# A change to a kernel

A Trainium2 kernel in Tile for eight cores. Each change is traced through the code before it is run; then its result is given, and at the end why.

## The reference

~~~python
import jax, jax.numpy as jnp
from jax import lax
import numpy as np
D_MODEL = 2048
BATCH = 1
SEQ = 512
DEPTH = 1
CHUNK = 64
QUERY_BLOCK = 128
D_MIX = D_MODEL
SB_WIDTH = D_MIX // 2
SB_HEADS = 8
SB_HEAD_DIM = SB_WIDTH // SB_HEADS
GLA_VALUE_WIDTH = D_MIX - SB_WIDTH
GLA_HEADS = 4
GLA_KEY_WIDTH = GLA_VALUE_WIDTH // 2
GLA_HEAD_K = GLA_KEY_WIDTH // GLA_HEADS
GLA_HEAD_V = GLA_VALUE_WIDTH // GLA_HEADS
GLA_GATE_RANK = 16
GLA_GATE_TAU = 16.0
NORM_EPS = 1e-6
SPLIT_SIZES = (SB_WIDTH, SB_WIDTH, SB_WIDTH, SB_WIDTH,
               GLA_KEY_WIDTH, GLA_KEY_WIDTH, GLA_VALUE_WIDTH,
               GLA_VALUE_WIDTH, GLA_GATE_RANK)
IN_WIDTH = sum(SPLIT_SIZES)
kernel_name = "hybrid_stickbreaking_gla_block"
def rms_norm(x, gain):
    xf = x.astype(jnp.float32)
    y = xf * lax.rsqrt(jnp.mean(xf * xf, axis=-1, keepdims=True) + NORM_EPS)
    return (y * gain.astype(jnp.float32)).astype(x.dtype)
def to_heads(t, n_heads):
    b, s, w = t.shape
    return t.reshape(b, s, n_heads, w // n_heads).transpose(0, 2, 1, 3)
def from_heads(t):
    b, h, s, d = t.shape
    return t.transpose(0, 2, 1, 3).reshape(b, s, h * d)
def stick_breaking_attention(q, k, v):
    _, _, s_len, d = q.shape
    scale = d ** -0.5
    outs = []
    for i in range(s_len // QUERY_BLOCK):
        start = i * QUERY_BLOCK
        end = start + QUERY_BLOCK
        qb = q[:, :, start:end].astype(jnp.float32)
        kb = k[:, :, :end].astype(jnp.float32)
        vb = v[:, :, :end].astype(jnp.float32)
        z = jnp.einsum('bhqd,bhkd->bhqk', qb, kb) * scale
        t_idx = start + jnp.arange(QUERY_BLOCK)[:, None]
        s_idx = jnp.arange(end)[None, :]
        mask = s_idx < t_idx
        log_fail = jnp.where(mask, jax.nn.log_sigmoid(-z), 0.0)
        later = lax.cumsum(log_fail, axis=3, reverse=True) - log_fail
        w = jnp.where(mask, jnp.exp(jax.nn.log_sigmoid(z) + later), 0.0)
        outs.append(jnp.einsum('bhqk,bhkd->bhqd', w, vb))
    return jnp.concatenate(outs, axis=2).astype(v.dtype)
def gated_linear_attention(q, k, v, log_alpha):
    b, h, s_len, dk = q.shape
    dv = v.shape[-1]
    n_c = s_len // CHUNK
    qf = (q.astype(jnp.float32) * dk ** -0.5).reshape(b, h, n_c, CHUNK, dk)
    kf = k.astype(jnp.float32).reshape(b, h, n_c, CHUNK, dk)
    vf = v.astype(jnp.float32).reshape(b, h, n_c, CHUNK, dv)
    cum = jnp.cumsum(log_alpha.astype(jnp.float32).reshape(b, h, n_c, CHUNK, dk), axis=3)
    q_dec = qf * jnp.exp(cum)
    k_inv = kf * jnp.exp(-cum)
    scores = jnp.einsum('bhncd,bhned->bhnce', q_dec, k_inv)
    causal = jnp.arange(CHUNK)[None, :] <= jnp.arange(CHUNK)[:, None]
    scores = jnp.where(causal, scores, 0.0)
    o_intra = jnp.einsum('bhnce,bhnev->bhncv', scores, vf)
    cum_last = cum[:, :, :, -1:, :]
    kv = jnp.einsum('bhncd,bhncv->bhndv', kf * jnp.exp(cum_last - cum), vf)
    chunk_decay = jnp.exp(cum_last[:, :, :, 0, :])
    def step(state, inp):
        dec, kv_c = inp
        return dec[..., None] * state + kv_c, state
    init = jnp.zeros((b, h, dk, dv), jnp.float32)
    _, states = lax.scan(step, init, (jnp.moveaxis(chunk_decay, 2, 0), jnp.moveaxis(kv, 2, 0)))
    states = jnp.moveaxis(states, 0, 2)
    o_inter = jnp.einsum('bhncd,bhndv->bhncv', q_dec, states)
    return (o_intra + o_inter).reshape(b, h, s_len, dv).astype(v.dtype)
def setup_float32(seed: int = 0) -> dict:
    key = jax.random.key(0)
    ks = jax.random.split(key, 11)
    f32 = jnp.float32
    x = jax.random.normal(ks[0], (BATCH, SEQ, D_MODEL), f32)
    norm_gain = 1.0 + 0.02 * jax.random.normal(ks[1], (DEPTH, D_MODEL), f32)
    w_in = jax.random.normal(ks[2], (DEPTH, D_MODEL, IN_WIDTH), f32) * D_MODEL ** -0.5
    sb_q_gain = 1.0 + 0.02 * jax.random.normal(ks[3], (DEPTH, SB_HEAD_DIM), f32)
    sb_k_gain = 1.0 + 0.02 * jax.random.normal(ks[4], (DEPTH, SB_HEAD_DIM), f32)
    sb_o_gain = 1.0 + 0.02 * jax.random.normal(ks[5], (DEPTH, SB_WIDTH), f32)
    gla_w_alpha = jax.random.normal(ks[6], (DEPTH, GLA_GATE_RANK, GLA_KEY_WIDTH), f32) * GLA_GATE_RANK ** -0.5
    gla_b_alpha = 0.1 * jax.random.normal(ks[7], (DEPTH, GLA_KEY_WIDTH), f32)
    gla_o_gain = 1.0 + 0.02 * jax.random.normal(ks[8], (DEPTH, GLA_VALUE_WIDTH), f32)
    w_out = jax.random.normal(ks[9], (DEPTH, D_MIX, D_MODEL), f32) * (0.5 * D_MIX ** -0.5)
    return {"x": x, "norm_gain": norm_gain, "w_in": w_in, "sb_q_gain": sb_q_gain,
            "sb_k_gain": sb_k_gain, "sb_o_gain": sb_o_gain, "gla_w_alpha": gla_w_alpha,
            "gla_b_alpha": gla_b_alpha, "gla_o_gain": gla_o_gain, "w_out": w_out}
def reference_float32(x, norm_gain, w_in, sb_q_gain, sb_k_gain, sb_o_gain, gla_w_alpha,
              gla_b_alpha, gla_o_gain, w_out):
    offsets = np.cumsum(SPLIT_SIZES)[:-1].tolist()
    for layer in range(DEPTH):
        h = rms_norm(x, norm_gain[layer])
        proj = jnp.einsum('bsd,de->bse', h, w_in[layer])
        (sb_q, sb_k, sb_v, sb_g, gl_q, gl_k, gl_v, gl_g, gl_lr) = jnp.split(proj, offsets, axis=-1)
        q = rms_norm(to_heads(sb_q, SB_HEADS), sb_q_gain[layer])
        k = rms_norm(to_heads(sb_k, SB_HEADS), sb_k_gain[layer])
        v = to_heads(sb_v, SB_HEADS)
        a_out = stick_breaking_attention(q, k, v)
        a_out = rms_norm(a_out, sb_o_gain[layer].reshape(SB_HEADS, 1, SB_HEAD_DIM))
        a_out = from_heads(a_out) * jax.nn.silu(sb_g)
        gate_logits = jnp.einsum('bsr,rk->bsk', gl_lr, gla_w_alpha[layer]) + gla_b_alpha[layer]
        log_alpha = jax.nn.log_sigmoid(gate_logits.astype(jnp.float32)) / GLA_GATE_TAU
        b_out = gated_linear_attention(to_heads(gl_q, GLA_HEADS), to_heads(gl_k, GLA_HEADS),
                                       to_heads(gl_v, GLA_HEADS), to_heads(log_alpha, GLA_HEADS))
        b_out = rms_norm(b_out, gla_o_gain[layer].reshape(GLA_HEADS, 1, GLA_HEAD_V))
        b_out = from_heads(b_out) * jax.nn.silu(gl_g)
        mixed = jnp.concatenate([a_out, b_out], axis=-1)
        x = x + jnp.einsum('bse,ed->bsd', mixed, w_out[layer]).astype(x.dtype)
    return x
_drawn_inputs = setup_float32
def setup_float32(seed=0):
    import zlib
    import numpy as np
    out = dict(_drawn_inputs(seed))
    spreads = {}
    factors = {'norm_gain': 5.157,
     'sb_q_gain': 8.0,
     'sb_k_gain': 8.0,
     'sb_o_gain': 8.0,
     'gla_b_alpha': 6.373,
     'gla_o_gain': 8.0}
    for name, (base, spread) in spreads.items():
        noise = np.random.default_rng([zlib.crc32(name.encode()), seed]).standard_normal(out[name].shape)
        drawn = base * np.exp(spread * noise) if base else spread * noise
        out[name] = __import__('jax').numpy.asarray(drawn.astype(out[name].dtype))
    for name, factor in factors.items():
        out[name] = (out[name] * factor).astype(out[name].dtype)
    return out
def setup_inputs():
    return {k: jnp.asarray(v).astype(jnp.bfloat16) for k, v in setup_float32(0).items()}
def reference(**inputs):
    out = reference_float32(**{k: v.astype(jnp.float32) for k, v in inputs.items()})
    return jax.tree.map(lambda v: v.astype(jnp.bfloat16), out)
~~~

## The kernel

This version passes the check below.

~~~python
from concourse import mybir, bass
from concourse.libnrt import PhysicalAddress, get_dma_mask_from_physical, logical_to_physical_core_id
BF = mybir.dt.bfloat16
FH = mybir.dt.float16
F32 = mybir.dt.float32
AF = mybir.ActivationFunctionType
OP = mybir.AluOpType
NODE = 128
CH = [(0, 0, 256), (0, 256, 512), (1, 0, 256), (1, 256, 512)]
NSEM = 10 + 2 * len(CH)
EPS = 1e-6
def input_shard_spec():
    return {"x": (None, "hbm", None), "w_out": (None, None, ("core_a", "core_b"))}
def inst(i):
    return getattr(i, "ins", i)
def phys_table(nid):
    return [logical_to_physical_core_id(l, nid, trn_type="TRN2") for l in range(NODE)]
def arms(tc, engines=(mybir.EngineType.Pool,)):
    same = phys_table(0) == phys_table(1)
    for arm in tc.SwitchCoreId(list(engines), n=NODE if same else 4 * NODE):
        tab = phys_table(arm.node_id_4 & 1)
        me = arm.pa.phys
        lg = tab.index(me)
        rank = lg % 8
        base = lg - rank
        yield rank, me, [tab[base + r] for r in range(8)]
def mask_to(me, dst, n, skip=0):
    full = get_dma_mask_from_physical(me, dst)
    es = [e for e in range(16) if full >> e & 1][skip:skip + n]
    assert len(es) == n
    return sum(1 << e for e in es)
def xfer(me, dst, n, src, dap, sem, skip=0):
    pa = PhysicalAddress.from_phys(dst)
    return bass.RemoteDMATransfer(
        dma_engine_mask=mask_to(me, dst, n, skip), srcs=[src],
        dsts=[bass.Dst(dap, rid=pa.rid, pnc=pa.pnc, write_sem=sem.sem)],
        alu_op=bass.HOSTGEN_ALU_COPY)
def kernel(tc, ins, outs):
    nc = tc.nc
    x = ins["x"][0]
    w_in = ins["w_in"][0].rearrange("(k p) c -> p k c", p=128)
    w_out = ins["w_out"][0].rearrange("(k p) c -> p k c", p=128)
    out = outs[0][0]
    pid = nc.sync.partition_id()
    hid = pid // 2
    V, A, G, T, S = nc.vector, nc.scalar, nc.gpsimd, nc.tensor, nc.sync
    PE = mybir.EngineType.PE
    with tc.tile_pool(name="cst", bufs=1) as cst, tc.tile_pool(name="big", bufs=1) as big, \
            tc.tile_pool(name="wk", bufs=8) as wk, \
            tc.tile_pool(name="ps", bufs=8, space=bass.MemoryType.PSUM) as psp:
        def ps(shape=(128, 512), dt=F32):
            return psp.tile(list(shape), dt, tag="ps", name="ps")
        def M(o, l, r, st, sp):
            T.matmul(o, l, r, start=st, stop=sp, skip_group_check=True)
        def c(j):
            return slice(128 * j, 128 * j + 128)
        allG = big.tile([128, 2, 8, 128], BF, name="allG")
        allS = big.tile([128, 2, 8, 128], BF, name="allS")
        stat2 = big.tile([2, 512], BF, name="stat2")
        gqk = big.tile([128, 2, 512], FH, name="gqk")
        sqk = big.tile([128, 2, 512], FH, name="sqk")
        xTp = big.tile([128, 2, 16, 128], FH, name="xTp")
        rsp = cst.tile([128, 2], F32, name="rsp")
        fin = big.tile([128, 4, 2048], BF, name="fin")
        grow = cst.tile([16, 128], BF, name="grow")
        A.dma_start(out=grow[:], in_=ins["norm_gain"][0].rearrange("(k p) -> k p", p=128))
        A.preload_act_table_set("natural_log_exp_and_others")
        xt = big.tile([128, 2, 2048], BF, name="xt")
        wsv = big.tile([128, 16, 128], BF, name="wsv")
        wgv = big.tile([128, 16, 144], BF, name="wgv")
        w_qk = big.tile([128, 16, 256], BF, name="w_qk")
        qkoff = hid * 256 + (pid % 2) * 1024
        S.dma_start(out=xt[:, 0, 0:1024], in_=x[0:128, 0:1024])
        S.dma_start(out=xt[:, 0, 1024:2048], in_=x[0:128, 1024:2048])
        S.dma_start(out=xt[:, 1, :], in_=x[128:256, :])
        S.dma_start(out=w_qk[:, 0:8, :], in_=w_in[:, 0:8, bass.ds(qkoff, 256)])
        S.dma_start(out=w_qk[:, 8:16, :], in_=w_in[:, 8:16, bass.ds(qkoff, 256)])
        prow = cst.tile([5, 128], BF, name="prow")
        walp = cst.tile([16, 128], BF, name="walp")
        for j, (nm, off) in enumerate([("sb_q_gain", None), ("sb_k_gain", None), ("gla_b_alpha", hid * 128),
                                       ("sb_o_gain", pid * 128), ("gla_o_gain", pid * 128)]):
            src = ins[nm][0]
            src = src if off is None else src[bass.ds(off, 128)]
            S.dma_start(out=prow[j:1 + j, :], in_=src.rearrange("(o p) -> o p", o=1))
        S.dma_start(out=walp[:], in_=ins["gla_w_alpha"][0][:, bass.ds(hid * 128, 128)])
        wo = big.tile([128, 16, 512], BF, name="wo")
        xres = big.tile([128, 2, 512], BF, name="xres")
        negm = cst.tile([128, 4, 128], BF, name="negm")
        V.memset(negm[:], 0.0)
        idb = cst.tile([128, 128], BF, name="idb")
        G.memset(idb[:], 1.0)
        G.affine_select(out=idb[:], in_=idb[:], pattern=[[-1, 128]], compare_op=OP.is_equal, fill=0.0,
                        base=0, channel_multiplier=1)
        zw = cst.tile([128, 512], BF, name="zw")
        V.memset(zw[:], 0.0)
        onesb = cst.tile([128, 128], BF, name="onesb")
        V.memset(onesb[:], 1.0)
        onesh = cst.tile([128, 128], FH, name="onesh")
        V.memset(onesh[:], 1.0)
        onesm = cst.tile([128, 128], BF, name="onesm")
        V.memset(onesm[:], 1.0 / 128)
        onec = cst.tile([128, 1], BF, name="onec")
        V.memset(onec[:], 1.0 / 256)
        negone = cst.tile([128, 128], BF, name="negone")
        V.memset(negone[:], -1.0)
        gmask = cst.tile([128, 128], F32, name="gmask")
        V.memset(gmask[:], 1.0)
        cmask = cst.tile([128, 512], F32, name="cmask")
        epsc = cst.tile([128, 1], F32, name="epsc")
        V.memset(epsc[:], EPS)
        with tc.collective(replica_groups=[list(range(8))],
                           shared_outs=[allG[:], allS[:], stat2[:], fin[:], gqk[:], sqk[:], xTp[:], rsp[:]], sems=NSEM) as cc, \
                tc.manual_schedule(engines={PE, mybir.EngineType.DVE}):
            s_stat, s_qk, s_sqk, s_r = cc.sems[0:4]
            s_x, s_G, s_S = cc.sems[4:6], cc.sems[6:8], cc.sems[8:10]
            s_F = [cc.sems[10:10 + len(CH)], cc.sems[10 + len(CH):10 + 2 * len(CH)]]
            vodd = V.partition_id() % 2
            pw = ps()
            for _ in range(5):
                M(pw[:], zw[:, 0:128], zw[:], True, True)
            pp = ps((128, 16), BF)
            T.transpose(pp[:], grow[:], idb[0:16, 0:16])
            gainT = cst.tile([128, 16], BF, name="gainT")
            V.tensor_copy(gainT[:], pp[:])
            xTo = big.tile([128, 2, 16, 128], FH, name="xTo")
            xT = big.tile([128, 4, 16, 128], FH, name="xT")
            rso = cst.tile([128, 2], F32, name="rso")
            rstd = cst.tile([128, 4], F32, name="rstd")
            ssq = cst.tile([128, 2], F32, name="ssq")
            RB = big.tile([128, 512], F32, name="RB")
            sv = [big.tile([128, 128], BF, name=f"sv{i}") for i in range(4)]
            gv = [big.tile([128, 144], BF, name=f"gv{i}") for i in range(4)]
            lrT = big.tile([16, 512], BF, name="lrT")
            def xpose(i):
                for hf in range(2):
                    p = ps((128, 8, 128), BF)
                    for k in range(8):
                        kk = hf * 8 + k
                        T.transpose(p[:, k, :], xt[:, i, kk * 128:kk * 128 + 128], idb[:])
                    ev = V.tensor_tensor(xTo[:, i, hf * 8:hf * 8 + 8, :], p[:],
                                         gainT[:, hf * 8:hf * 8 + 8].unsqueeze(2).to_broadcast([128, 8, 128]), OP.mult)
                A.activation(wo[:, 0:4, :].rearrange("p a b -> p (a b)"), xt[:, i, :], AF.Square, accum_out=ssq[:, i:i + 1])
                return ev
            def vproj(i, w, dst, n):
                pv = ps()
                for k in range(16):
                    M(pv[:, 0:n], xT[:, i, k, :], w[:, k, :], k == 0, k == 15)
                A.activation(dst[i][:], pv[:, 0:n], AF.Copy, scale=rstd[:, i:i + 1])
            def proj(p, w, ks=range(16)):
                for k in ks:
                    M(p[:], w[:, k, :], xT[:, :, k, :], k == 0, k == 15)
            pqk = [ps(), ps()]
            def qkproj(i, ks):
                src = xTo if i < 2 else xTp
                for h in range(2):
                    for k in ks:
                        M(pqk[h][:, c(i)], w_qk[:, k, c(h)], src[:, i % 2, k, :], k == 0, k == 15)
            k0, k1 = range(0, 8), range(8, 16)
            xpose(0)
            gate_ev = xpose(1)
            A.activation(rso[:], ssq[:], AF.Ln, bias=epsc[:], scale=1.0 / 2048)
            A.activation(rso[:], rso[:], AF.Exp, scale=-0.5)
            for rank, me, ph in arms(tc):
                for i in range(2):
                    for hf in range(2):
                        hs = slice(hf * 8, hf * 8 + 8)
                        cc.remote_dma_fused([xfer(me, ph[rank ^ 1], 16, xTo[:, i, hs, :], xTp[:, i, hs, :], s_x[i])])
                cc.remote_dma_fused([xfer(me, ph[rank ^ 1], 1, rso[:], rsp[:], s_r)])
            cc.wait_inc(s_x[0], 32, acquire=[xTp[:, 0]])
            cc.wait_inc(s_x[1], 32, acquire=[xTp[:, 1]])
            cc.wait_inc(s_r, 1, acquire=[rsp[:]])
            nu = cst.tile([128, 128], BF, name="nu")
            G.affine_select(out=nu[:], in_=negone[:], pattern=[[-1, 128]], compare_op=OP.is_gt, fill=0.0,
                            base=0, channel_multiplier=1)
            G.affine_select(out=negm[:], in_=negm[:], pattern=[[0, 4], [1, 128]], compare_op=OP.is_gt, fill=-1e20,
                            base=0, channel_multiplier=-1)
            G.affine_select(out=gmask[:], in_=gmask[:], pattern=[[1, 128]], compare_op=OP.is_ge, fill=0.0,
                            base=0, channel_multiplier=-1)
            G.memset(gmask[0:64, 64:128], 0.0)
            G.memset(cmask[:], 1.0)
            G.memset(cmask[:].rearrange("p (n c) -> p n c", c=64)[:, :, 0:1], 0.0)
            def late_dma(t, src, after):
                wi = S.dma_start(out=t, in_=src)
                tc.add_manual_dep(inst(wi), inst(after).name,
                                  mybir.DependencyInfo(mybir.DependencyClass.Sync, mybir.DependencyReason.DATA),
                                  reason="loads follow the pair exchange")
            def load_w(name, off, after):
                t = big.tile([128, 16, 128], BF, name=name)
                late_dma(t[:], w_in[:, :, bass.ds(off, 128)], after)
                return t
            late_dma(wgv[:, :, 0:128], w_in[:, :, bass.ds(pid * 128 + 5120, 128)], gate_ev)
            late_dma(wgv[:, :, 128:144], w_in[:, :, 7168:7184], gate_ev)
            w_glx = load_w("w_glx", hid * 128 + (pid % 2) * 512 + 4096, gate_ev)
            late_dma(wsv[:], w_in[:, :, bass.ds(pid * 128 + 2048, 128)], gate_ev)
            w_sbg = load_w("w_sbg", pid * 128 + 3072, gate_ev)
            qkproj(0, k0)
            qkproj(0, k1)
            qkproj(1, k0)
            qkproj(1, k1)
            qkproj(2, range(16))
            qkproj(3, range(16))
            V.tensor_copy(xT[:, bass.ds(vodd * 2, 2), :, :], xTo[:])
            def norm1(p):
                sq = wk.tile([128, 512], BF, tag="sq", name="sq", bufs=3)
                A.activation(sq[:], p[:], AF.Square)
                return sq
            pb = ps()
            for i in range(4):
                dg = wk.tile([128, 128], FH, tag="dg", name="dg", bufs=4)
                V.tensor_scalar(dg[:], idb[:], (rso, rsp)[i // 2][:, i % 2:i % 2 + 1], None, OP.mult)
                M(pb[:, c(i)], onesh[:], dg[:], True, True)
            V.tensor_copy(xT[:, bass.ds(2 - vodd * 2, 2), :, :], xTp[:])
            V.tensor_copy(rstd[:, bass.ds(vodd * 2, 2)], rso[:])
            V.tensor_copy(rstd[:, bass.ds(2 - vodd * 2, 2)], rsp[:])
            RBl = wk.tile([128, 512], F32, tag="t", name="RBl")
            V.tensor_copy(RBl[:], pb[:])
            raw = [wk.tile([128, 512], F32, tag="t", name="raw") for _ in range(2)]
            sq = [None] * 2
            for h in range(2):
                V.tensor_tensor(raw[h][:], pqk[h][:], RBl[:], OP.mult)
                sq[h] = norm1(raw[h])
            V.tensor_copy(RB[:, bass.ds(vodd * 256, 256)], RBl[:, 0:256])
            V.tensor_copy(RB[:, bass.ds(256 - vodd * 256, 256)], RBl[:, 256:512])
            vproj(0, wgv, gv, 144)
            vproj(1, wgv, gv, 144)
            qx = big.tile([128, 2, 512], FH, name="qx")
            for h in range(2):
                pm = ps()
                M(pm[:], onesm[:], sq[h][:], True, True)
                f = wk.tile([128, 512], F32, tag="t", name="f")
                A.activation(f[:], pm[:], AF.Ln, bias=epsc[:])
                A.activation(f[:], f[:], AF.Exp, scale=-0.5)
                qxi = V.tensor_tensor(qx[:, h, :], raw[h][:], f[:], OP.mult)
            w_glg = load_w("w_glg", pid * 128 + 6144, qxi)
            ppb = ps((128, 5), BF)
            T.transpose(ppb[:], prow[:], idb[0:5, 0:5])
            prmf = cst.tile([128, 5], F32, name="prmf")
            V.tensor_copy(prmf[:], ppb[:])
            qg, kg, balp, sbog, glog = (prmf[:, j:j + 1] for j in range(5))
            qgs = cst.tile([128, 1], F32, name="qgs")
            V.tensor_scalar(qgs[:], qg, kg, 128.0 ** -0.5, OP.mult, OP.mult)
            for rank, me, ph in arms(tc):
                o = rank % 2
                cc.remote_dma_fused([xfer(me, ph[rank - o + h], 4, qx[:, h, 256 * j:256 * j + 256],
                                          sqk[:, o, 256 * (o ^ j):256 * (o ^ j) + 256], s_sqk, skip=8 * h + 4 * j)
                                     for h in range(2) for j in range(2)])
            cc.wait_inc(s_sqk, 16, acquire=[sqk[:]])
            for i in (2, 3):
                vproj(i, wgv, gv, 144)
            px = ps()
            proj(px, w_glx, range(0, 4))
            pl = ps((16, 512), BF)
            for i in range(4):
                T.transpose(pl[:, c(i)], gv[i][:, 128:144], idb[:])
            V.tensor_copy(lrT[:], pl[:])
            proj(px, w_glx, range(4, 8))
            pL = ps()
            M(pL[:], walp[:], lrT[:], True, True)
            proj(px, w_glx, range(8, 16))
            na = wk.tile([128, 512], F32, tag="t", name="na")
            A.activation(na[:], pL[:], AF.Abs, bias=balp)
            A.activation(na[:], na[:], AF.Exp, scale=-1.0)
            A.activation(na[:], na[:], AF.Ln, bias=1.0)
            la = wk.tile([128, 512], F32, tag="t", name="la")
            V.tensor_scalar(la[:], pL[:], balp, 0.0, OP.add, OP.min)
            gx = big.tile([128, 512], FH, name="gx")
            qn = sqk[:, 0, :]
            kn = big.tile([128, 512], FH, name="kn")
            V.tensor_scalar(kn[:], sqk[:, 1, :], qgs[:], None, OP.mult)
            gxi = V.tensor_tensor(gx[:], px[:], RB[:], OP.mult)
            for r0, r1 in ((0, 8), (8, 16)):
                late_dma(wo[:, r0:r1, :], w_out[:, r0:r1, :], gxi)
            late_dma(xres[:], x[:, bass.ds((pid // 2) * 512, 512)].rearrange("(t p) c -> p t c", p=128), gxi)
            for rank, me, ph in arms(tc):
                o = rank % 2
                cc.remote_dma_fused([xfer(me, ph[d], 8, gx[:], gqk[:, o, :], s_qk, skip=8 * j)
                                     for j, d in enumerate([rank, rank ^ 1])])
            cc.wait_inc(s_qk, 16, acquire=[gqk[:]])
            V.tensor_tensor(la[:], la[:], na[:], OP.subtract)
            cum = wk.tile([128, 512], F32, tag="t", name="cum")
            V.tensor_tensor_scan(cum[:], cmask[:], la[:], 0.0, OP.mult, OP.add)
            Ep = big.tile([128, 512], F32, name="Ep")
            Em = big.tile([128, 512], F32, name="Em")
            A.activation(Em[:], cum[:], AF.Exp, scale=-1.0 / 16)
            A.activation(Ep[:], cum[:], AF.Exp, scale=1.0 / 16)
            dec = Ep[:].rearrange("p (n c) -> p n c", c=64)[:, :, 63:64]
            zD, zE, zF = ps(), ps(), ps()
            M(zD[:], idb[:], negm[:].rearrange("p a b -> p (a b)"), True, False)
            for j in range(4):
                M(zD[:, c(j)], kn[:, c(j)], qn[:, c(j)], False, True)
            M(zE[:, 0:384], kn[:, c(0)], qn[:, 128:512], True, True)
            M(zE[:, 384:512], kn[:, c(2)], qn[:, 384:512], True, True)
            M(zF[:, 0:256], kn[:, c(1)], qn[:, 256:512], True, True)
            ki = big.tile([128, 512], BF, name="ki")
            V.tensor_tensor(ki[:], gqk[:, 1, :], Em[:], OP.mult)
            kd = big.tile([128, 512], BF, name="kd")
            V.tensor_tensor(kd[:].rearrange("p (n c) -> p n c", c=64), ki[:].rearrange("p (n c) -> p n c", c=64),
                            dec.to_broadcast([128, 8, 64]), OP.mult)
            qd = big.tile([128, 512], BF, name="qd")
            V.scalar_tensor_tensor(qd[:], gqk[:, 0, :], 128.0 ** -0.5, Ep[:], OP.mult, OP.mult)
            nl, ls = [], []
            for z, n in ((zD, 512), (zE, 512), (zF, 256)):
                a = wk.tile([128, 512], F32, tag="t", name="a")
                A.activation(a[:, 0:n], z[:, 0:n], AF.Abs)
                A.activation(a[:, 0:n], a[:, 0:n], AF.Exp, scale=-1.0)
                A.activation(a[:, 0:n], a[:, 0:n], AF.Ln, bias=1.0)
                t1 = big.tile([128, 512], BF, name=f"nl{len(nl)}")
                t2 = big.tile([128, 512], BF, name=f"ls{len(nl)}")
                V.scalar_tensor_tensor(t1[:, 0:n], z[:, 0:n], 0.0, a[:, 0:n], OP.max, OP.add)
                V.scalar_tensor_tensor(t2[:, 0:n], z[:, 0:n], 0.0, a[:, 0:n], OP.min, OP.subtract)
                nl.append(t1)
                ls.append(t2)
            for i in range(4):
                vproj(i, wsv, sv, 128)
            def gate1(p):
                g = wk.tile([128, 512], F32, tag="t", name="g")
                V.tensor_tensor(g[:], p[:], RB[:], OP.mult)
                V.tensor_scalar(g[:], g[:], -40.0, None, OP.max)
                return g
            def gate2(g, nm):
                e = wk.tile([128, 512], F32, tag="t", name="e")
                A.activation(e[:], g[:], AF.Exp, scale=-1.0)
                A.activation(e[:], e[:], AF.Ln, bias=1.0)
                A.activation(e[:], e[:], AF.Exp, scale=-1.0)
                sg = big.tile([128, 512], F32, name=nm)
                V.tensor_tensor(sg[:], g[:], e[:], OP.mult)
                return sg
            pg = ps()
            proj(pg, w_sbg, range(0, 8))
            pT = ps((128, 4, 128), BF)
            for j in range(4):
                T.transpose(pT[:, j, :], kd[:, c(j)], idb[:])
            kdT = big.tile([128, 4, 128], BF, name="kdT")
            A.activation(kdT[:], pT[:], AF.Copy)
            psc = ps()
            for j in range(4):
                M(psc[:, c(j)], ki[:, c(j)], qd[:, c(j)], True, True)
            sT = big.tile([128, 4, 128], BF, name="sT")
            V.tensor_tensor(sT[:], psc[:].rearrange("p (a b) -> p a b", a=4),
                            gmask[:].unsqueeze(1).to_broadcast([128, 4, 128]), OP.mult)
            proj(pg, w_sbg, range(8, 16))
            gS = gate1(pg)
            pkv = [ps(), ps()]
            for n in range(7):
                b = n % 2
                M(pkv[b][:, c(n // 2)], kdT[64 * b:64 * b + 64, n // 2, :], gv[n // 2][64 * b:64 * b + 64, 0:128],
                  True, True)
            St = [None] + [big.tile([128, 128], BF, name=f"St{n}") for n in range(1, 8)]
            A.activation(St[1][:], pkv[0][:, 0:128], AF.Copy)
            for n in range(1, 7):
                V.scalar_tensor_tensor(St[n + 1][:], St[n][:], dec[:, n, :], pkv[n % 2][:, c(n // 2)], OP.mult, OP.add)
            D, E, F = nl
            PD, PE_, PF = ps(), ps(), ps()
            M(PD[:], nu[:], D[:], True, False)
            M(PD[:], idb[:], ls[0][:], False, True)
            M(PE_[:], nu[:], E[:], True, False)
            M(PE_[:, 0:128], negone[:], D[:, c(1)], False, False)
            M(PE_[:, 128:384], negone[:], F[:, 0:256], False, False)
            M(PE_[:, 128:256], negone[:], D[:, c(2)], False, False)
            M(PE_[:, 256:384], negone[:], E[:, 384:512], False, False)
            M(PE_[:, 256:384], negone[:], D[:, c(3)], False, False)
            M(PE_[:, 384:512], negone[:], D[:, c(3)], False, False)
            M(PE_[:], idb[:], ls[1][:], False, True)
            M(PF[:, 0:256], nu[:], F[:, 0:256], True, False)
            M(PF[:, 0:128], negone[:], D[:, c(2)], False, False)
            M(PF[:, 128:256], negone[:], E[:, 384:512], False, False)
            M(PF[:, 128:256], negone[:], D[:, c(3)], False, False)
            M(PF[:, 0:256], idb[:], ls[2][:, 0:256], False, True)
            w = []
            for P_, n in ((PD, 512), (PE_, 512), (PF, 256)):
                t = big.tile([128, 512], BF, name=f"w{len(w)}")
                A.activation(t[:, 0:n], P_[:, 0:n], AF.Exp)
                w.append(t)
            wD, wE, wF = w
            sgS = gate2(gS, "sgS")
            ph_ = [ps(), ps()]
            def glg(h, ks):
                for k in ks:
                    M(ph_[h][:, 0:256], w_glg[:, k, :], xT[:, h:4:2, k, :], k == 0, k == 15)
            glg(0, range(0, 4))
            po = ps()
            M(po[:, c(0)], sv[0][:], wD[:, c(0)], True, True)
            M(po[:, 128:512], sv[0][:], wE[:, 0:384], True, False)
            M(po[:, c(1)], sv[1][:], wD[:, c(1)], False, True)
            M(po[:, 256:512], sv[1][:], wF[:, 0:256], False, False)
            M(po[:, c(2)], sv[2][:], wD[:, c(2)], False, True)
            M(po[:, c(3)], sv[2][:], wE[:, 384:512], False, False)
            M(po[:, c(3)], sv[3][:], wD[:, c(3)], False, True)
            sqo = norm1(po)
            pO = ps()
            for j in range(4):
                M(pO[:, c(j)], gv[j][:, 0:128], sT[:, j, :], True, False)
                for n in (2 * j, 2 * j + 1):
                    if n:
                        M(pO[:, 64 * n:64 * n + 64], St[n][:], qd[:, 64 * n:64 * n + 64], False, True)
            gsq = norm1(pO)
            glg(0, range(4, 7))
            pm = ps()
            M(pm[:], onesm[:], sqo[:], True, True)
            glg(0, range(7, 10))
            pst = ps((1, 512))
            M(pst[:], onec[:], gsq[:], True, True)
            glg(0, range(10, 16))
            gm = wk.tile([128, 512], F32, tag="t", name="gm")
            V.scalar_tensor_tensor(gm[:], po[:], sbog, sgS[:], OP.mult, OP.mult)
            strow = big.tile([1, 512], BF, name="strow")
            V.tensor_copy(strow[:], pst[:])
            for rank, me, ph in arms(tc):
                o = rank % 2
                cc.remote_dma_fused([xfer(me, ph[d], 1, strow[:], stat2[o:o + 1, :], s_stat, skip=j)
                                     for j, d in enumerate([rank, rank ^ 1])])
            cc.wait_inc(s_stat, 2, acquire=[stat2[:]])
            f = wk.tile([128, 512], F32, tag="t", name="f")
            A.activation(f[:], pm[:], AF.Ln, bias=epsc[:])
            A.activation(f[:], f[:], AF.Exp, scale=-0.5)
            def tl(t, h):
                return t[:].rearrange("p (b a f) -> p a b f", a=2, f=128)[:, h]
            mixS = big.tile([128, 2, 4, 2, 128], BF, name="mixS")
            def dup(t, h):
                V.tensor_copy(t[:, h, 1], t[:, h, 0])
                V.tensor_copy(t[:, h, 2:4], t[:, h, 0:2])
            def send(dst, src, h, sem):
                return cc.remote_dma_broadcast_einops(dst[:, h], src[:, h].rearrange("p d b f -> p (d b f)"),
                                                      remote_sem=sem[h], rearrange="R p (S f) -> S p R f")
            V.tensor_tensor(mixS[:, 0, 0], tl(gm, 0), tl(f, 0), OP.mult)
            A.activation(mixS[:, 0, 1:4], mixS[:, 0, 0].unsqueeze(1).to_broadcast([128, 3, 2, 128]), AF.Copy)
            cc.wait_inc(s_S[0], send(allS, mixS, 0, s_S), acquire=[allS[:, 0]])
            fS = f
            gh = wk.tile([128, 512], F32, tag="t", name="g")
            eh = wk.tile([128, 512], F32, tag="t", name="e")
            def gevac(h):
                V.tensor_tensor(tl(gh, h), ph_[h][:, 0:256].rearrange("p (b f) -> p b f", f=128), tl(RB, h), OP.mult)
                V.tensor_scalar(tl(gh, h), tl(gh, h), -40.0, None, OP.max)
            og = wk.tile([128, 512], F32, tag="t", name="og")
            mixG = big.tile([128, 2, 4, 2, 128], BF, name="mixG")
            def gprod(h):
                V.scalar_tensor_tensor(tl(og, h), tl(pO, h), glog, tl(gh, h), OP.mult, OP.mult)
            def gln(h):
                A.activation(tl(eh, h), tl(gh, h), AF.Exp, scale=-1.0)
                A.activation(tl(eh, h), tl(eh, h), AF.Ln, bias=1.0)
            def gexp(h):
                V.scalar_tensor_tensor(tl(eh, h), tl(f, h), 0.5, tl(eh, h), OP.mult, OP.add)
                A.activation(tl(eh, h), tl(eh, h), AF.Exp, scale=-1.0)
            gevac(0)
            gln(0)
            V.tensor_tensor(mixS[:, 1, 0], tl(gm, 1), tl(fS, 1), OP.mult)
            dup(mixS, 1)
            incS = send(allS, mixS, 1, s_S)
            gprod(0)
            glg(1, range(0, 8))
            pms = ps()
            M(pms[:], onesb[0:2, :], stat2[:], True, True)
            glg(1, range(8, 16))
            f = wk.tile([128, 512], F32, tag="t", name="f")
            A.activation(tl(f, 0), tl(pms, 0), AF.Ln, bias=epsc[:])
            gexp(0)
            gevac(1)
            V.tensor_tensor(mixG[:, 0, 0], tl(og, 0), tl(eh, 0), OP.mult)
            dup(mixG, 0)
            cc.wait_inc(s_S[1], incS, acquire=[allS[:, 1]])
            cc.wait_inc(s_G[0], send(allG, mixG, 0, s_G), acquire=[allG[:, 0]])
            A.activation(tl(f, 1), tl(pms, 1), AF.Ln, bias=epsc[:])
            gln(1)
            gprod(1)
            gexp(1)
            V.tensor_tensor(mixG[:, 1, 0], tl(og, 1), tl(eh, 1), OP.mult)
            dup(mixG, 1)
            cc.wait_inc(s_G[1], send(allG, mixG, 1, s_G), acquire=[allG[:, 1]])
            pout = [ps() for _ in CH]
            def oS(q):
                h, a, b = CH[q]
                for r in range(8):
                    M(pout[q][:, 0:b - a], allS[:, h, r, :], wo[:, r, a:b], r == 0, False)
            def oG(q):
                h, a, b = CH[q]
                for r in range(8):
                    M(pout[q][:, 0:b - a], allG[:, h, r, :], wo[:, 8 + r, a:b], False, r == 7)
                V.tensor_tensor(fin[:, h, a:b], pout[q][:, 0:b - a], xres[:, h, a:b], OP.add)
            oS(0)
            oS(1)
            oS(2)
            oG(0)
            oG(1)
            oG(2)
            oS(3)
            oG(3)
            f4 = fin[:].rearrange("p t (j c) -> p t j c", j=4)
            o4 = out.rearrange("(t p) (j c) -> p t j c", p=128, j=4)
            for rank, me, ph in arms(tc, (mybir.EngineType.Pool, mybir.EngineType.SP, mybir.EngineType.Activation)):
                for q, (h, a, b) in enumerate(CH):
                    if rank:
                        t, j = 2 * (rank % 2) + h, rank // 2
                        cc.remote_dma_fused([xfer(me, ph[0], 8, fin[:, h, a:b], f4[:, t, j, a:b], s_F[rank % 2][q])])
                    else:
                        cc.wait_inc(s_F[0][q], 24, acquire=[f4[:, h, 1:4, a:b]])
                        cc.wait_inc(s_F[1][q], 32, acquire=[f4[:, 2 + h, :, a:b]])
                        S.dma_start(out=o4[:, h, :, a:b], in_=f4[:, h, :, a:b])
                        A.dma_start(out=o4[:, 2 + h, :, a:b], in_=f4[:, 2 + h, :, a:b])
~~~

## The check

Each version is built for the chip and then run in the instruction-level simulator with its race detector on. The run must end, and the outputs must be finite and agree with the reference within bounds. A version can fail by a data race, a semaphore race, a deadlock, NaN or inf, wrong values, a read of memory that it has not written, or a refusal by the build. The simulator fills memory that was never written with NaN and refuses most reads of bytes that still belong to an earlier tile. Tile gives a tile its slot at its first write; tiles of one tag take their slots in the order in which the code first writes them, while other ready work may be reordered; a deadlock over slots is found when the kernel is built.

## Change 1, to the kernel above

~~~diff
--- before.py
+++ after.py
@@ -1,3 +1,4 @@
+from contextlib import ExitStack
 from concourse import mybir, bass
 from concourse.libnrt import PhysicalAddress, get_dma_mask_from_physical, logical_to_physical_core_id
 BF = mybir.dt.bfloat16
@@ -72,9 +73,10 @@
         qkoff = hid * 256 + (pid % 2) * 1024
         S.dma_start(out=xt[:, 0, 0:1024], in_=x[0:128, 0:1024])
         S.dma_start(out=xt[:, 0, 1024:2048], in_=x[0:128, 1024:2048])
-        S.dma_start(out=xt[:, 1, :], in_=x[128:256, :])
-        S.dma_start(out=w_qk[:, 0:8, :], in_=w_in[:, 0:8, bass.ds(qkoff, 256)])
-        S.dma_start(out=w_qk[:, 8:16, :], in_=w_in[:, 8:16, bass.ds(qkoff, 256)])
+        S.dma_start(out=xt[:, 1, 0:1024], in_=x[128:256, 0:1024])
+        S.dma_start(out=xt[:, 1, 1024:2048], in_=x[128:256, 1024:2048])
+        for k in range(0, 16, 4):
+            S.dma_start(out=w_qk[:, k:k + 4, :], in_=w_in[:, k:k + 4, bass.ds(qkoff, 256)])
         prow = cst.tile([5, 128], BF, name="prow")
         walp = cst.tile([16, 128], BF, name="walp")
         for j, (nm, off) in enumerate([("sb_q_gain", None), ("sb_k_gain", None), ("gla_b_alpha", hid * 128),
@@ -85,14 +87,14 @@
         S.dma_start(out=walp[:], in_=ins["gla_w_alpha"][0][:, bass.ds(hid * 128, 128)])
         wo = big.tile([128, 16, 512], BF, name="wo")
         xres = big.tile([128, 2, 512], BF, name="xres")
+        zw = cst.tile([128, 512], BF, name="zw")
+        V.memset(zw[:], 0.0)
         negm = cst.tile([128, 4, 128], BF, name="negm")
         V.memset(negm[:], 0.0)
         idb = cst.tile([128, 128], BF, name="idb")
         G.memset(idb[:], 1.0)
         G.affine_select(out=idb[:], in_=idb[:], pattern=[[-1, 128]], compare_op=OP.is_equal, fill=0.0,
                         base=0, channel_multiplier=1)
-        zw = cst.tile([128, 512], BF, name="zw")
-        V.memset(zw[:], 0.0)
         onesb = cst.tile([128, 128], BF, name="onesb")
         V.memset(onesb[:], 1.0)
         onesh = cst.tile([128, 128], FH, name="onesh")
@@ -110,7 +112,8 @@
         V.memset(epsc[:], EPS)
         with tc.collective(replica_groups=[list(range(8))],
                            shared_outs=[allG[:], allS[:], stat2[:], fin[:], gqk[:], sqk[:], xTp[:], rsp[:]], sems=NSEM) as cc, \
-                tc.manual_schedule(engines={PE, mybir.EngineType.DVE}):
+                ExitStack() as order:
+            order.enter_context(tc.manual_schedule(engines={PE, mybir.EngineType.DVE, mybir.EngineType.Activation}))
             s_stat, s_qk, s_sqk, s_r = cc.sems[0:4]
             s_x, s_G, s_S = cc.sems[4:6], cc.sems[6:8], cc.sems[8:10]
             s_F = [cc.sems[10:10 + len(CH)], cc.sems[10 + len(CH):10 + 2 * len(CH)]]
@@ -120,7 +123,7 @@
                 M(pw[:], zw[:, 0:128], zw[:], True, True)
             pp = ps((128, 16), BF)
             T.transpose(pp[:], grow[:], idb[0:16, 0:16])
-            gainT = cst.tile([128, 16], BF, name="gainT")
+            gainT = cst.tile([128, 16], F32, name="gainT")
             V.tensor_copy(gainT[:], pp[:])
             xTo = big.tile([128, 2, 16, 128], FH, name="xTo")
             xT = big.tile([128, 4, 16, 128], FH, name="xT")
@@ -131,15 +134,19 @@
             sv = [big.tile([128, 128], BF, name=f"sv{i}") for i in range(4)]
             gv = [big.tile([128, 144], BF, name=f"gv{i}") for i in range(4)]
             lrT = big.tile([16, 512], BF, name="lrT")
-            def xpose(i):
-                for hf in range(2):
-                    p = ps((128, 8, 128), BF)
-                    for k in range(8):
-                        kk = hf * 8 + k
+            def xpose(i, on_act):
+                for g in range(4):
+                    p = ps((128, 4, 128), BF)
+                    for k in range(4):
+                        kk = g * 4 + k
                         T.transpose(p[:, k, :], xt[:, i, kk * 128:kk * 128 + 128], idb[:])
-                    ev = V.tensor_tensor(xTo[:, i, hf * 8:hf * 8 + 8, :], p[:],
-                                         gainT[:, hf * 8:hf * 8 + 8].unsqueeze(2).to_broadcast([128, 8, 128]), OP.mult)
-                A.activation(wo[:, 0:4, :].rearrange("p a b -> p (a b)"), xt[:, i, :], AF.Square, accum_out=ssq[:, i:i + 1])
+                    if g in on_act:
+                        for k in range(4):
+                            kk = g * 4 + k
+                            ev = A.activation(xTo[:, i, kk, :], p[:, k, :], AF.Copy, scale=gainT[:, kk:kk + 1])
+                    else:
+                        ev = V.tensor_tensor(xTo[:, i, g * 4:g * 4 + 4, :], p[:],
+                                             gainT[:, g * 4:g * 4 + 4].unsqueeze(2).to_broadcast([128, 4, 128]), OP.mult)
                 return ev
             def vproj(i, w, dst, n):
                 pv = ps()
@@ -155,11 +162,14 @@
                 for h in range(2):
                     for k in ks:
                         M(pqk[h][:, c(i)], w_qk[:, k, c(h)], src[:, i % 2, k, :], k == 0, k == 15)
-            k0, k1 = range(0, 8), range(8, 16)
-            xpose(0)
-            gate_ev = xpose(1)
+            xpose(0, (1,))
+            gate_ev = xpose(1, (1, 3))
+            for i in range(2):
+                A.activation(wo[:, 0:4, :].rearrange("p a b -> p (a b)"), xt[:, i, :], AF.Square, accum_out=ssq[:, i:i + 1])
             A.activation(rso[:], ssq[:], AF.Ln, bias=epsc[:], scale=1.0 / 2048)
             A.activation(rso[:], rso[:], AF.Exp, scale=-0.5)
+            order.close()
+            order.enter_context(tc.manual_schedule(engines={PE, mybir.EngineType.DVE}))
             for rank, me, ph in arms(tc):
                 for i in range(2):
                     for hf in range(2):
@@ -193,10 +203,9 @@
             w_glx = load_w("w_glx", hid * 128 + (pid % 2) * 512 + 4096, gate_ev)
             late_dma(wsv[:], w_in[:, :, bass.ds(pid * 128 + 2048, 128)], gate_ev)
             w_sbg = load_w("w_sbg", pid * 128 + 3072, gate_ev)
-            qkproj(0, k0)
-            qkproj(0, k1)
-            qkproj(1, k0)
-            qkproj(1, k1)
+            for k in range(0, 16, 4):
+                for i in range(2):
+                    qkproj(i, range(k, k + 4))
             qkproj(2, range(16))
             qkproj(3, range(16))
             V.tensor_copy(xT[:, bass.ds(vodd * 2, 2), :, :], xTo[:])
@@ -465,7 +474,7 @@
             gexp(1)
             V.tensor_tensor(mixG[:, 1, 0], tl(og, 1), tl(eh, 1), OP.mult)
             dup(mixG, 1)
-            cc.wait_inc(s_G[1], send(allG, mixG, 1, s_G), acquire=[allG[:, 1]])
+            incG = send(allG, mixG, 1, s_G)
             pout = [ps() for _ in CH]
             def oS(q):
                 h, a, b = CH[q]
@@ -476,22 +485,29 @@
                 for r in range(8):
                     M(pout[q][:, 0:b - a], allG[:, h, r, :], wo[:, 8 + r, a:b], False, r == 7)
                 V.tensor_tensor(fin[:, h, a:b], pout[q][:, 0:b - a], xres[:, h, a:b], OP.add)
+            f4 = fin[:].rearrange("p t (j c) -> p t j c", j=4)
+            def out_send(q, rank, me, ph):
+                h, a, b = CH[q]
+                cc.remote_dma_fused([xfer(me, ph[0], 8, fin[:, h, a:b], f4[:, 2 * (rank % 2) + h, rank // 2, a:b],
+                                          s_F[rank % 2][q])])
             oS(0)
             oS(1)
             oS(2)
             oG(0)
+            for rank, me, ph in arms(tc):
+                if rank:
+                    out_send(0, rank, me, ph)
+            cc.wait_inc(s_G[1], incG, acquire=[allG[:, 1]])
             oG(1)
             oG(2)
             oS(3)
             oG(3)
-            f4 = fin[:].rearrange("p t (j c) -> p t j c", j=4)
             o4 = out.rearrange("(t p) (j c) -> p t j c", p=128, j=4)
             for rank, me, ph in arms(tc, (mybir.EngineType.Pool, mybir.EngineType.SP, mybir.EngineType.Activation)):
                 for q, (h, a, b) in enumerate(CH):
-                    if rank:
-                        t, j = 2 * (rank % 2) + h, rank // 2
-                        cc.remote_dma_fused([xfer(me, ph[0], 8, fin[:, h, a:b], f4[:, t, j, a:b], s_F[rank % 2][q])])
-                    else:
+                    if rank and q:
+                        out_send(q, rank, me, ph)
+                    elif rank == 0:
                         cc.wait_inc(s_F[0][q], 24, acquire=[f4[:, h, 1:4, a:b]])
                         cc.wait_inc(s_F[1][q], 32, acquire=[f4[:, 2 + h, :, a:b]])
                         S.dma_start(out=o4[:, h, :, a:b], in_=f4[:, h, :, a:b])
~~~

### Trace

1. The diff, hunk by hunk.
 - Import: `ExitStack`.
 - Loads: `xt[:, 1, :]` in two column halves; `w_qk` in four k-quarters.
 - `zw` is made and zeroed earlier.
 - `manual_schedule` goes through `order` and now covers Activation until `order.close()`; then it is re-entered with PE and DVE.
 - `gainT` becomes F32.
 - `xpose(i, on_act)`: four groups of four transposes in tag "ps", some evacuated by ScalarE; the two `Square`s move after both calls; `gate_ev` may be an ACT instruction.
 - `qkproj` calls: tiles 0 and 1 alternate in k-quarters, in banks `pqk[0]` and `pqk[1]`.
 - `s_G[1]` wait moves after `oG(0)`, via `incG`.
 - `out_send`: chunk 0 goes out early in a Pool switch; the last switch skips q = 0 for nonzero ranks.

2. Loads. `xt[:, 1, 0:1024]` and `[1024:2048]` cover the old 2048 columns. `range(0, 16, 4)` gives k slices 0:4, 4:8, 8:12, 12:16, all 16 rows of `w_qk`. Every byte read later is still written. Closed. `zw` is zeroed before `M(pw[:], zw[:, 0:128], zw[:], True, True)`; only the order of two VectorE memsets changes.

3. `gainT` in F32. `V.tensor_copy(gainT[:], pp[:])` reads a bf16 PSUM tile and writes SBUF in fp32. Its readers are `tensor_tensor` (one PSUM input, one SBUF input) and `A.activation(..., AF.Copy, scale=gainT[:, kk:kk + 1])`, a [128,1] fp32 pointer of the same form as `scale=rstd[:, i:i + 1]`. The outputs are fp16 in SBUF, so the PSUM write-dtype rule does not arise. Closed.

4. `xpose` coverage. g = 0: kk 0..3; g = 1: 4..7; g = 3: 12..15. In call 0, g = 1 goes to ACT and 0, 2, 3 to DVE; in call 1, g = 1 and 3 go to ACT. All 16 kk of `xTo` are written once per i. Each p is 4 × 128 × 2 = 1024 bytes, within one bank, and every transpose row is an even run starting on a 4-byte boundary. Could ACT read `p[:, 0, :]` while PE still writes `p[:, 3, :]` in that bank? All four transposes precede the reads in the code, and Tile serializes any same-bank pair of two engines within a tensor. Closed.

5. Slots. Written in order: `pw`, `pp`, then four p tiles, then four more: ten, over eight slots. The ninth and tenth need two releases; `pw` is finished by PE alone, and `pp` by the `gainT` copy, which waits only on PE's earlier transpose. Then `pqk[0]` and `pqk[1]` need slots released by evacuations of the first groups on DVE or ACT. ACT's fixed order is g = 1 of call 0, then g = 1 and 3 of call 1, then the Squares, `Ln`, `Exp`; none waits on a later PE tile. No cycle.

6. Squares. Both write `wo[:, 0:4, :]` as scratch and read `xt[:, i, :]`; `ssq[:, 0]` and `ssq[:, 1]` are both written before `A.activation(rso[:], ssq[:], AF.Ln, ...)`. `wo` is loaded later through `late_dma(..., gxi)`. `gate_ev` only sets when the weight loads start. Closed.

7. `qkproj` order. The inner line is `M(pqk[h][:, c(i)], w_qk[:, k, c(h)], src[:, i % 2, k, :], k == 0, k == 15)`. Tiles 0 and 1 share the bank `pqk[h]`: c(0) is columns 0..127 and c(1) is 128..255, fp32, with all 128 partitions written. Is a group still open when another group starts there?
 The old order finished i = 0 over k 0..15 before i = 1 issued its k = 0. By hand for the new one, h = 0:
 - k = 0, i = 0: start on c(0), bits of the bank cleared, c(0) written and its bits set; k = 1, 2, 3 add.
 - k = 0, i = 1: start on c(1). The Trainium skill's PSUM page says a `first_mm` matmul clears the written bits, not the data, of the whole 2 KiB bank over the quadrants written. So the bits of c(0) are cleared too. c(1) is written, its bits set; k = 1, 2, 3 add.
 - k = 4, i = 0: start False, bits of c(0) clear, so it overwrites. The sum over k = 0..3 is lost. k = 5, 6, 7 add.
 - k = 4, i = 1: start False, bits of c(1) set; adds.
 - Trips k = 8 and 12 issue no start, so both groups add.
 At k = 15, c(1) holds k = 0..15 and c(0) holds only k = 4..15: 1536 of 2048 contraction rows. h = 1 repeats this in `pqk[1]`.

8. Does something restore it? `qkproj(2, range(16))` starts on c(2), after c(0) is done; data are untouched. PE completes matmuls in program order, so no reordering saves it, and DVE/PE are manually scheduled. `skip_group_check=True` is passed, so that group check does not stand in the way. The reader `V.tensor_tensor(raw[h][:], pqk[h][:], RBl[:], OP.mult)` takes the finite, short sum.

9. Size of the effect. On every core, columns c(0) are 128 tokens of q or k for a head, missing a quarter of the contraction. `norm1` and `qx` then normalize, so scale is hidden but direction changes (correlation about √0.75 ≈ 0.87). The gains carry a factor 8 each, so z has a spread near 64·128·128^-0.5/√128 ≈ 64, and an error of tens in z. The stick-breaking weights are rebuilt wholesale, and the head output is normalized and scaled by a gain near 8. Two of the four token tiles (each core's own first tile) are hit in q and k alike. This is far above rounding.

10. `s_G[1]`. `incG = send(...)` is issued before the early switch and the wait comes before `oG(1)`. `oG(0)` has h = 0 and reads `allG[:, 0]`, acquired earlier; `oG(2)` and `oG(3)` have h = 1 and read `allG[:, 1]` after the wait. The early `out_send(0, ...)` needs only `oG(0)`, so no circle with other cores' half-1 sends. Closed.

11. `s_F`. For q = 0, ranks 2, 4, 6 send 8 each once: 24; ranks 1, 3, 5, 7: 32. The last switch sends under `if rank and q`, so q = 0 is not doubled; `elif rank == 0` keeps rank 0's waits. Destination blocks such as rank 1's (t = 2, j = 0) miss rank 0's own t = 0, 1, j = 0, so later DVE writes to `fin` do not overlap. Closed.

12. Weighing. Steps 2 to 6, 10 and 11 leave no fault. Step 7 is certain on every schedule: the start of tile 1 clears the bits of the open tile 0 in the same bank, and its first quarter is overwritten. No error is raised, values are finite, and the final comparison should fail.

Verdict before the run: it gives wrong values (chance of passing: 3 in 100).

### Result

The version gave wrong values.

~~~text
AssertionError: relative error 3.631417e-01 > 2e-2
assert 0.36314170405274276 < 0.02
~~~

## Trying a fix

Step 7 found it: relative error 3.631417e-01 against 2e-2 fits `c(0)` of `pqk[0]` and `pqk[1]` missing k = 0..3. Only tile 0 may start the shared bank while both groups are open; tile 1 then overwrites cleared columns. This keeps the interleaving and adds no matmul.

~~~diff
--- before.py
+++ after.py
@@ -162,5 +162,5 @@
                 for h in range(2):
                     for k in ks:
-                        M(pqk[h][:, c(i)], w_qk[:, k, c(h)], src[:, i % 2, k, :], k == 0, k == 15)
+                        M(pqk[h][:, c(i)], w_qk[:, k, c(h)], src[:, i % 2, k, :], k == 0 and i != 1, k == 15)
             xpose(0, (1,))
             gate_ev = xpose(1, (1, 3))
~~~

Tile 0's start clears the bits of `c(1)` as well, so tile 1 overwrites at k = 0 and adds fifteen times; tile 0 keeps all 16 terms. Tiles 2 and 3 start after both are complete, and clearing bits leaves their data. The risks are a stale bit or NaN if tile 1 came first, which PE's fixed order excludes, and a fault in the early sends that the wrong values hid. Neither weighs much. Chance of passing: 90 in 100.

The patched version passed the check.

The pass confirms that the early start flag of tile 1 was the fault. The patch cures it: `k == 0 and i != 1` leaves one start in each bank while tiles 0 and 1 are both open, and gives up none of the change. A zero matmul over the whole of each bank, with no later starts, would also have served. The patched version was not run on a chip, and no run tested the other hunks alone.

## Why change 1 failed

The rule comes from the Trainium skill's PSUM page: a `first_mm` matmul clears the written bits, not the data, of its whole bank over the quadrants it writes, and a later matmul without the flag overwrites where the bit is clear. Before the change the same `M` line stood, but tile 0 finished all 16 k before tile 1 started, so a cleared bit no longer mattered. By that page a chip would be harmed in the same way, silently; not run there.

The trace in hindsight. The forecast was right, by the real cause: step 7 decided it, and step 8 rightly found nothing that restores the sum.

Step 9 is false in "Two of the four token tiles (each core's own first tile) are hit in q and k alike". `qkoff` gives even cores q and odd cores k, and c(0) is each core's own first tile. By `256 * (o ^ j)`, q is damaged only at columns 0..127 and k only at 256..383: one tile each. The size estimate in that step was a guess, though the error came out large.

The pass of the patched version, which differs only in the start flag, shows that the remaining changes of steps 2 to 6, 10 and 11 together pass the check.

To carry over. When a change interleaves matmul accumulation groups that share a PSUM bank and quadrants, check which start flags fire while another group in that bank is still open; on trn2, groups that are open together may have the start on the first matmul issued there only, with the groups on disjoint columns, or the region may be zeroed first and no matmul there given a start. Groups on disjoint columns that are each finished before the next one starts may each have their own start.
